# A change to a kernel

A Trainium2 kernel in raw Bass. Each change is traced through the code before it is run; then its result is given, and at the end why.

## The inputs

From the reference program:

~~~python
D_MODEL = 1024
BATCH = 1
SEQ = 512
DEPTH = 2
HEAD_DIM = 64
N_HEADS_MOBA = 8
N_HEADS_DIL = 8
N_HEADS_EVEN = N_HEADS_MOBA + N_HEADS_DIL
EVEN_WIDTH = N_HEADS_EVEN * HEAD_DIM
MOBA_BLOCK = 256
MOBA_TOPK = 3
MOBA_Q_CHUNK = 32
DIL_PAIRS = ((128, 1), (512, 4), (2048, 16))
N_HEADS_DIFF = 8
DIFF_HEAD_DIM = 64
DIFF_WIDTH = N_HEADS_DIFF * 2 * DIFF_HEAD_DIM
DIFF_Q_BLOCK = 128
DIFF_EPS = 1e-5
D_FF = 2816
CONV_WIDTH = 3
ROPE_THETA = 10000.0
NORM_EPS = 1e-6
N_EVEN = (DEPTH + 1) // 2
N_ODD = DEPTH // 2
f32 = jnp.float32
RET_HEADS = 4
RET_QK_DIM = 128
RET_V_DIM = 256
MLSTM_HEADS = 4
MLSTM_QK_DIM = 128
MLSTM_V_DIM = 256
CONV_WIDTH_2 = 4
CHUNK = 128
D_FF_2 = -(-8 * D_MODEL // (3 * 256)) * 256
ROPE_BASE = 10000.0
NORM_EPS_2 = 1e-5
DEEPNORM_ALPHA = (2 * DEPTH) ** 0.25
DEEPNORM_BETA = (8 * DEPTH) ** -0.25
RET_QK = RET_HEADS * RET_QK_DIM
RET_V = RET_HEADS * RET_V_DIM
ML_QK = MLSTM_HEADS * MLSTM_QK_DIM
ML_V = MLSTM_HEADS * MLSTM_V_DIM
def setup_inputs(seed=0):
    out = dict(first_inputs(seed))
    for name, value in second_inputs(seed + 1).items():
        if name != "x":
            out[name + "_2"] = value
    return out
def setup_inputs(seed=0):
    import zlib
    import numpy as np
    out = dict(_drawn_inputs(seed))
    spreads = {}
    factors = {'odd_lambda_q1': 3.726,
     'odd_lambda_k2': 8.0,
     'b_merge_2': 8.0,
     'conv_b_2': 8.0,
     'ret_norm_g_2': 36.179,
     'mlstm_norm_g_2': 34.876}
    for name, (base, spread) in spreads.items():
        noise = np.random.default_rng([zlib.crc32(name.encode()), seed]).standard_normal(out[name].shape)
        drawn = base * np.exp(spread * noise) if base else spread * noise
        out[name] = __import__('jax').numpy.asarray(drawn.astype(out[name].dtype))
    for name, factor in factors.items():
        out[name] = (out[name] * factor).astype(out[name].dtype)
    return out
~~~

## The kernel

This version passes the check below. Parts that the changes do not touch are left out, as marked.

~~~python
import math
from contextlib import ExitStack
import numpy as np
import concourse.bass as bass
from concourse import mybir
from concourse.alu_op_type import AluOpType as ALU
F32 = mybir.dt.float32
F32R = mybir.dt.float32r
BF16 = mybir.dt.bfloat16
ACT = mybir.ActivationFunctionType
AX_X = mybir.AxisListType.X
P = 128
S = 512
D = 1024
DT = D // P
# ... lines 16 to 29 left out
    at, out = 0, {}
# ... lines 31 to 48 left out
def weight_units():
    out = []
    def fm(name, layer, k, c0, c1):
        for c in range(c0, c1, 256):
            for k0 in range(0, k // P, 4):
                out.append((name, layer, k0, min(4, k // P - k0), c, 256))
    def tm(name, layer, k, c0, c1):
# ... lines 56 to 61 stand in the diff
            fm("ffn_w_up", layer, D, D_FF + c, D_FF + c + 256)
        fm("ffn_w_down", layer, D_FF, 0, D)
    fm("even_w_in", 0, D, 0, 2 * D)
    tm("even_w_in", 0, D, 2 * D, 3 * D)
    fm("even_w_out", 0, D, 0, D)
    ffn(0)
    fm("odd_w_qkv", 0, D, 0, 2 * D)
    tm("odd_w_qkv", 0, D, 2 * D, 3 * D)
    fm("odd_w_out", 0, D, 0, D)
# ... lines 71 to 77 stand in the diff
        fm("w_in_2", l, D, rg, rg + 1024)
        for c in range(0, D, 256):
            fm("w_in_2", l, D, ga + c, ga + c + 256)
            fm("w_proj_ret_2", l, D, c, c + 256)
        fm("w_in_2", l, D, mo, mo + 1024)
        for c in range(0, D, 256):
# ... lines 84 to 92 stand in the diff
SUMSQ, SUM, SPREAD, SPARE = 4, 5, 6, 7
ON_POOL = 6
K = 1024
UNITS = weight_units()
N_UNITS = len(UNITS)
# ... lines 98 to 100 left out
        self.make, self.sems, self.count, self.at, self.final = make, {}, {}, {}, False
# ... lines 102 to 107 left out
    def mark(self, flow, *keys, by=1):
        self.count[flow] = self.count.get(flow, 0) + by
        for key in keys:
            self.at[flow, key] = self.count[flow]
        return self.sem(flow), by
    def after(self, flow, key):
        value = self.at.get((flow, key), 0)
        assert value or not self.final, (flow, key)
        return self.sem(flow), value
class Counting:
    def matmul(self, *a, **k):
        return self
# ... lines 120 to 125 left out
    def wait_ge(self, sem, value):
        if value > self.passed.get(sem.name, 0):
            self.passed[sem.name] = value
            self.engine.wait_ge(sem, value)
class Memory:
    def __init__(self, nc, banks):
        self.banks = banks
        self.bank = [banks[:, b * S:(b + 1) * S] for b in range(8)]
# ... lines 134 to 136 left out
        at = lambda name, shape, dt, offset: nc.alloc_sbuf_tensor_at(name, shape, dt, offset=offset)
        self.x = at("x_resid", [P, DT, S], F32, base)
        self.h_hi = at("h_hi", [P, DT, S], F32R, h)
        self.h_lo = at("h_lo", [P, DT, S], F32R, h + 16 * K)
        self.raw = [at(f"w_raw{i}", [P, UNIT], F32, ring + 4 * K * i) for i in range(RAW)]
        self.w_hi = [at(f"w_hi{i}", [P, UNIT], F32R, ring + 4 * K * (RAW + i)) for i in range(HL)]
        self.w_lo = [at(f"w_lo{i}", [P, UNIT], F32R, ring + 4 * K * (RAW + HL + i)) for i in range(HL)]
        self.scr = [at(f"scratch{i}", [P, S], F32, big + 88 * K + 2 * K * i) for i in range(4)]
# ... lines 145 to 158 left out
        self.tally = small("diagonals", S)
# ... lines 160 to 162 left out
        for st in "ed":
# ... lines 164 to 207 left out
class Panels:
    def __init__(self, next_unit):
        self.next_unit, self.turn = next_unit, 0
    def fm(self, tiles, k_tiles, tile0=0, beside=None, in_third=None):
        for panel in range(tiles // 2):
            for _ in range(-(-k_tiles // 4)):
# ... lines 214 to 217 left out
                if in_third and panel == 2:
                    in_third()
                    in_third = None
# ... lines 221 to 224 left out
        for panel in range(2):
# ... lines 226 to 230 left out
        for _ in beside:
# ... lines 232 to 257 left out
def pe_program(e, fl, m):
    w = Once(e)
    mark, after, bank = fl.mark, fl.after, m.bank
    freed = [None] * 8
    at = {"unit": 0, "turn": 0}
    def bank_is_free(b):
        if freed[b]:
            w.wait_ge(*after(*freed[b]))
    def unit_is_split():
        u = at["unit"]
        at["unit"] += 1
        w.wait_ge(*after("w_hi", u))
# ... lines 270 to 277 stand in the diff
            kt = 0
            while kt < k_tiles:
                u = unit_is_split()
                nk = UNITS[u][3]
                wh = m.w_hi[u % HL][:, 0:nk * 256].rearrange("p (k c) -> p k c", k=nk)
                wl = m.w_lo[u % HL][:, 0:nk * 256].rearrange("p (k c) -> p k c", k=nk)
                if split_end and panel == tiles // 2 - 1 and kt + nk == k_tiles:
                    for j, b in enumerate(banks):
                        for k in range(nk):
                            for step, (wt, a) in enumerate(((wh, hi), (wh, lo), (wl, hi))):
                                mm = e.matmul(bank[b][:, :], wt[:, k, j * P:(j + 1) * P], a[:, kt + k, :],
                                              start=False, stop=k == nk - 1 and step == 2)
                        mm.then_inc(*mark("gemm", ("tile", st, f0 + j), *[("unit", u)] * j))
                    break
                for k in range(nk):
                    w.wait_ge(*after(ready[0], (ready[2], kt)))
                    w.wait_ge(*after(ready[1], (ready[2], kt)))
                    for step, (wt, a) in enumerate(((wh, hi), (wh, lo), (wl, hi))):
                        for j, b in enumerate(banks):
                            if kt == 0 and step == 0:
                                bank_is_free(b)
                            mm = e.matmul(bank[b][:, :], wt[:, k, j * P:(j + 1) * P], a[:, kt, :],
                                          start=kt == 0 and step == 0, stop=kt == k_tiles - 1 and step == 2)
                    kt += 1
                mm.then_inc(*mark("gemm", ("unit", u), *[("tile", st, f0 + j) for j in range(2) if kt == k_tiles]))
                if beside:
                    beside()
                    beside = None
                if in_third and panel == 2:
                    in_third()
                    in_third = None
            for j, b in enumerate(banks):
# ... lines 310 to 315 stand in the diff
                u = unit_is_split()
                wh = m.w_hi[u % HL][:, :].rearrange("p (k c) -> p k c", k=2)
                wl = m.w_lo[u % HL][:, :].rearrange("p (k c) -> p k c", k=2)
                for k in range(2):
                    kt = kt0 + k
                    w.wait_ge(*after(ready[0], (ready[2], kt)))
                    w.wait_ge(*after(ready[1], (ready[2], kt)))
                    for pair in ((0, 1), (2, 3)):
                        for step, (a, wt) in enumerate(((hi, wh), (lo, wh), (hi, wl))):
                            for t in pair:
                                if kt == 0 and step == 0:
                                    bank_is_free(t)
                                mm = e.matmul(bank[t][:, :], a[:, kt, t * P:(t + 1) * P], wt[:, k, :],
                                              start=kt == 0 and step == 0, stop=kt == DT - 1 and step == 2)
                                if step == 2 and kt == DT - 1:
                                    keys = [("tm", st, panel, t)] + [("unit", u)] * (t == 3)
                                    mm.then_inc(*mark("gemm", *keys))
                                    freed[t] = evacuated(panel, t)
                if kt != DT - 1:
                    mm.then_inc(*mark("gemm", ("unit", u)))
                next(beside, None)
        for _ in beside:
            pass
    def keep_clock(n):
        w.wait_ge(*after("masks", 0))
        bank_is_free(SPARE)
        for _ in range(n):
            e.matmul(bank[SPARE][:, :], m.ident_bf, m.causal_t_bf, start=True, stop=True)
    def sum_square(tile, first, last, *keys):
        w.wait_ge(*after("small_in", 2))
        bank_is_free(SUMSQ)
        for tb in range(TB):
# ... lines 348 to 357 stand in the diff
        sum_square(m.tally, True, False, (st, "tally"))
        for f in (6, 7):
            w.wait_ge(*after("squared", (st, f)))
            sum_square(m.scr[4 + f % 2], False, f == 7, (st, f))
        freed[SUMSQ] = ("root", st)
    def spread_columns(b, first):
        for tb in range(TB):
            mm = e.matmul(bank[b][:, tb * P:(tb + 1) * P], every_column(m.stats[:, first + tb:first + tb + 1]), m.ident[:, :],
                          start=tb == 0, stop=True, skip_group_check=True)
        return mm
    def spread_inverse(st):
        w.wait_ge(*after("r_col", st))
        bank_is_free(SPREAD)
        spread_columns(SPREAD, 208).then_inc(*mark("spread", st))
    def spread_for_products(st):
        spread_inverse(st)
        freed[SPREAD] = ("r_bc", st)
    def attention(st):
        q, k, v, prob, prob_t = m.q[st], m.k[st], m.v[st], m.prob[st], m.prob_t[st]
        results = 2 if st == "e" else 1
        turn = {"s": 0, "t": 0}
        def scores(g, i, score_banks=(0, 1, 2, 3)):
# ... lines 380 to 389 left out
            for c in range(2):
                p0 = c * HD
                e.matmul(bank[b[c]][:, 0:width], q[p0:p0 + HD, g, i * P:(i + 1) * P], k[p0:p0 + HD, g, 0:width],
                         start=st == "e", stop=True, skip_group_check=True).then_inc(*mark("scores", (st, g, i, c)))
# ... lines 394 to 420 left out
        def head_squares(n):
# ... lines 422 to 425 left out
            for tb in range(TB):
                mm = e.matmul(bank[b][:, tb:tb + 1], m.scr[4 + n % 2][:, tb * P:(tb + 1) * P], m.ones[:, 0:1],
                              start=tb == 0, stop=True, skip_group_check=True)
            mm.then_inc(*mark("headsq", n))
            freed[b] = ("head_sums", n)
        def finish_heads(f0, f1):
            yield
            for f in range(f0, f1):
# ... lines 434 to 436 left out
                w.wait_ge(*after("head_inv", f0))
# ... lines 438 to 447 left out
        ready = ("h_hi", "h_lo", st)
# ... lines 449 to 457 left out
        for what, g, i in attention_steps(st):
# ... lines 459 to 464 left out
            elif what == "head_squares":
                head_squares(g)
            elif what == "finish_some":
                next(finishing, None)
            elif what == "finish_next":
                for _ in finishing:
                    pass
                finishing = finish_heads(g, i)
        return lambda: [None for _ in finishing]
    def ffn(tag, st, conv):
# ... lines 475 to 480 stand in the diff
            gemm_fm("v" + tag, 2, DT, m.h_hi, m.h_lo, ready, lambda f: ("value_in", (tag, f)), 2 * panel)
# ... lines 482 to 488 stand in the diff
    for layer, st in enumerate("ed"):
# ... lines 490 to 525 stand in the diff
        ready = ("h_hi", "h_lo", st)
        def products(kind, h, score_banks, prepare_banks):
            if kind == "m":
                b = prepare_banks[h % 2]
                w.wait_ge(*after("row_max", L))
                w.wait_ge(*after("tables_in", "select" + L))
                bank_is_free(b)
                e.matmul(bank[b][:, :], m.select[:, h * P:(h + 1) * P], m.row[1][layer][0:NH2, :],
                         start=True, stop=True).then_inc(*mark("row_spread", (L, h)))
                freed[b] = ("gates", (L, h))
            yield
            if kind == "r":
                q_h, k_h = m.rq[layer][:, h, :], m.rk[layer][:, h, :]
                w.wait_ge(*after("roped", (L, h)))
                w.wait_ge(*after("roped", (L, NH2 + h)))
            else:
                q_h, k_h = m.mqk[layer][:, h, :], m.mqk[layer][:, NH2 + h, :]
                w.wait_ge(*after("mqk", (L, h)))
                w.wait_ge(*after("mqk", (L, NH2 + h)))
            for sb in range(TB):
                b, width = score_banks[sb % 2], (TB - sb) * P
                bank_is_free(b)
                e.matmul(bank[b][:, 0:width], k_h[:, sb * P:(sb + 1) * P], q_h[:, sb * P:S],
                         start=True, stop=True).then_inc(*mark("scores", (kind + L, h, sb)))
                freed[b] = ("weighted", (kind + L, h, sb))
                if sb % 2:
                    yield
        def outputs(kind, h):
# ... lines 554 to 562 left out
            for tb in range(TB):
                b = 4 + tb
                bank_is_free(b)
                for sb in range(tb + 1):
                    w.wait_ge(*after("weighted", (kind + L, h, sb)))
                    o = e.matmul(bank[b][:, 0:cols], sm[:, TRI[sb] + (tb - sb) * P:TRI[sb] + (tb - sb + 1) * P],
                                 v[:, sb, h * cols:(h + 1) * cols], start=sb == 0, stop=sb == tb)
                o.then_inc(*mark("outputs", (kind + L, h, tb)))
                freed[b] = ("out_row" if kind == "r" else "out_den", (kind + L, h, tb))
        def begin(kind):
            yield
            for h in range(2):
                yield from products(kind, h, (4, 5), (6, 7))
        def finish(kind):
            for h in range(NH2):
                coming = products(kind, h + 2, (0, 1), (2, 3)) if h + 2 < NH2 else iter(())
                next(coming, None)
# ... lines 580 to 586 stand in the diff
        bank_is_free(GB)
        for kt in range(DT):
            w.wait_ge(*after("x_shifted" if layer else "x_normed", (st, kt)))
            g = e.matmul(bank[GB][0:36, :], m.p("w_if" + L, kt * 36, 36), m.x[:, kt, :], start=kt == 0, stop=kt == DT - 1)
        g.then_inc(*mark("gate_rows", L))
        freed[GB] = ("row_z", L)
        gemm_fm("mqk" + L, DT, DT, m.h_hi, m.h_lo, ready, lambda f: ("mqk_copy", (L, f)))
        R = slice(0, NH2)
        w.wait_ge(*after("row_a", L))
        bank_is_free(6)
        for tb in range(TB):
            e.transpose(bank[6][:, tb * 4:tb * 4 + 4], m.row[2][layer][R, tb * P:(tb + 1) * P], m.ident[R, R])
        w.wait_ge(*after("row_floor", L))
        for tb in range(TB):
            t1 = e.transpose(bank[6][:, 16 + tb * 4:20 + tb * 4], m.row[0][layer][R, tb * P:(tb + 1) * P], m.ident[R, R])
        t1.then_inc(*mark("row_columns", L))
        freed[6] = ("floor", L)
# ... lines 604 to 623 left out
        for panel in range(DT // 2):
# ... lines 625 to 627 left out
        for panel in range(DT // 2):
            gemm_fm("gb" + L, 2, DT, m.h_hi, m.h_lo, ready, lambda f: ("merge_gate", ("m" + L, f)), 2 * panel)
            gemm_fm("pm" + L, 2, DT, m.z_hi[layer], m.z_lo[layer], ("z_hi", "z_lo", "m" + L), lambda f: ("merged_m", (L, f)), 2 * panel)
        gemm_fm("wo" + L, DT, DT, m.mix_hi[layer], m.mix_lo[layer], ("mix_hi", "mix_lo", L), lambda f: ("x_new", ("wo" + L, f)),
                in_third=lambda: centre("u" + L, "wo" + L), split_end=True)
# ... lines 633 to 636 left out
def act_program(e, fl, m, x_in):
    w = Once(e)
    mark, after, bank, scr, stats = fl.mark, fl.after, m.bank, m.scr, m.stats
    at = {"unit": 0, "split": 0}
    def split_unit():
        u = at["split"]
        if u < N_UNITS:
            n = UNITS[u][3] * UNITS[u][5]
            w.wait_ge(*after(f"raw_landed{u % RAW}", u))
            if u >= HL:
                w.wait_ge(*after("gemm", ("unit", u - HL)))
            e.activation(m.w_hi[u % HL][:, 0:n], m.raw[u % RAW][:, 0:n], ACT.Copy).then_inc(*mark("w_hi", u))
# ... lines 649 to 654 left out
    def square(st, f):
        if f == 0:
            e.activation(m.tally[:, :], m.x[:, 0, :], ACT.Square).then_inc(*mark("squared", (st, 0)))
            return
        if f >= 3:
            w.wait_ge(*after("tally", (st, f - 2)))
        e.activation(scr[4 + f % 2][:, :], m.x[:, f, :], ACT.Square).then_inc(*mark("squared", (st, f)))
    def root(st, eps, summed):
        w.wait_ge(*after("sumsq", summed))
        e.activation(stats[:, 208:212], bank[SUMSQ][:, 0:TB], ACT.Sqrt, bias=m.eps[:, eps:eps + 1],
                     scale=1.0 / D).then_inc(*mark("root", st))
# ... lines 666 to 670 left out
    def residual(gemm, st, k_tiles, gain, beside=None):
        for tiles in walk.fm(DT, k_tiles, beside=beside):
# ... lines 673 to 681 left out
    def attention(st):
# ... lines 683 to 744 left out
        turn = {"s": 0, "t": 0}
# ... lines 746 to 754 left out
        for _ in walk.fm(DT, DT):
# ... lines 756 to 760 left out
        for panel in walk.tm(early_scores()):
# ... lines 762 to 784 left out
        for f, _ in tiles:
            w.wait_ge(*after(made, (tag, f)))
            e.activation(m.hid_hi[int(tag)][:, f, :], scr[2 + f % 2][:, :], ACT.Copy).then_inc(*mark("hid_hi", (tag, f)))
    def conv_ffn(tag, st):
# ... lines 789 to 791 left out
        def gates(tiles):
# ... lines 793 to 797 left out
            for f, _ in tiles:
                w.wait_ge(*after("first_tap", (tag, f)))
                e.activation(scr[f % 2][:, :], scr[f % 2][:, :], ACT.Silu).then_inc(*mark("gate_act", (tag, f)))
        for panel in range(FT // 2):
            first = panel == 0
# ... lines 803 to 806 left out
            for tiles in walk.fm(2, DT, 2 * panel):
                for f, _ in tiles:
                    w.wait_ge(*after("value_in", (tag, f)))
# ... lines 810 to 813 left out
    def ffn(tag):
        for panel in range(FT // 2):
            for tiles in walk.fm(2, DT, 2 * panel):
                for f, b in tiles:
                    w.wait_ge(*after("gemm", ("tile", "g" + tag, f)))
                    if f >= 2:
                        w.wait_ge(*after("value_in", (tag, f - 2)))
                    e.activation(scr[f % 2][:, :], bank[b][:, :], ACT.Silu).then_inc(*mark("gate_act", (tag, f)))
            for tiles in walk.fm(2, DT, 2 * panel):
                hidden(tag, tiles, "value_in")
    def layer_norm(st, gemm, k_tiles, shift, split):
        def centre():
            load_root_table()
            w.wait_ge(*after("x_sum", st))
            e.activation(m.r_bc[:, :], bank[SUM][:, :], ACT.Copy, scale=-2.0 / D).then_inc(*mark("centre", st))
        def centred_square(f, s):
            e.activation(scr[s][:, :], m.x[:, f, :], ACT.Square).then_inc(*mark("centred_sq", (st, f)))
        for tiles in walk.fm(DT, k_tiles, in_third=centre):
            if tiles[0][0] == 4:
                for f in range(4):
                    w.wait_ge(*after("centred", (st, f)))
                    centred_square(f, f)
        for f in (4, 5):
            w.wait_ge(*after("x_new", (gemm, f)))
# ... lines 838 to 844 stand in the diff
        e.activation(stats[:, 216:220], bank[SPREAD][:, 0:TB], ACT.Square, scale=1.0 / D).then_inc(*mark("mean_sq", st))
        w.wait_ge(*after("var", st))
        e.activation(stats[:, 208:212], stats[:, 220:224], ACT.Sqrt, bias=m.eps[:, 1:2]).then_inc(*mark("root", st))
        if split:
            for f in range(DT):
                w.wait_ge(*after("x_normed", (st, f)))
                e.activation(m.h_hi[:, f, :], m.x[:, f, :], ACT.Identity, bias=m.p(shift, f)).then_inc(*mark("h_hi", (st, f)))
        for f in range(DT):
            w.wait_ge(*after("h_lo" if split else "x_normed", (st, f)))
            e.activation(m.x[:, f, :], m.x[:, f, :], ACT.Identity, bias=m.p(shift, f)).then_inc(*mark("x_shifted", (st, f)))
# ... lines 855 to 861 left out
    def outputs(kind, h):
        for tb in range(TB):
            c = h * TB + tb
            w.wait_ge(*after("outputs", (kind + L, h, tb)))
            e.activation(m.tm[kind][layer][:, tb, h * DV:(h + 1) * DV], bank[4 + tb][:, 0:DV],
                         ACT.Copy).then_inc(*mark("out_row", (kind + L, h, tb)))
            if kind == "m":
                e.activation(stats[:, 48 + c:49 + c], bank[4 + tb][:, DV:DV + 1],
                             ACT.Copy).then_inc(*mark("out_den", (kind + L, h, tb)))
# ... lines 871 to 895 left out
        for panel in range(DT // 2):
            for tiles in walk.fm(2, DT, 2 * panel):
                for f, b in tiles:
                    w.wait_ge(*after("gemm", ("tile", ("rg" if kind == "r" else "mo") + L, f)))
# ... lines 900 to 908 left out
        for tiles in walk.fm(2, DT, 2 * panel):
            for f, b in tiles:
                w.wait_ge(*after("gemm", ("tile", ("ga" if kind == "r" else "gb") + L, f)))
# ... lines 912 to 929 left out
    for n, st in enumerate("ed"):
# ... lines 931 to 938 left out
    for layer in range(DEPTH):
        L = str(layer)
        for tiles in walk.fm(DT, DT):
            for f, b in tiles:
                w.wait_ge(*after("gemm", ("tile", "qk" + L, f)))
# ... lines 944 to 947 left out
        for panel in walk.tm(iter(())):
# ... lines 949 to 955 left out
        z, _, a_row, _ = [t[layer] for t in m.row]
# ... lines 957 to 965 left out
        for tiles in walk.fm(DT, DT):
            for f, b in tiles:
                w.wait_ge(*after("gemm", ("tile", "mqk" + L, f)))
# ... lines 969 to 983 left out
        for panel in walk.tm(early_gates()):
# ... lines 985 to 992 left out
        for panel in range(DT // 2):
# ... lines 994 to 997 left out
        for panel in range(DT // 2):
# ... lines 999 to 1006 left out
def dve_program(e, fl, m):
    w = Once(e)
    mark, after, bank, scr, stats = fl.mark, fl.after, m.bank, m.scr, m.stats
    at = {"unit": 0, "split": 0}
    swapped = []
    def split_unit():
        u = at["split"]
        if u < N_UNITS:
            n = UNITS[u][3] * UNITS[u][5]
            w.wait_ge(*after("w_hi", u))
            e.tensor_tensor(m.w_lo[u % HL][:, 0:n], m.raw[u % RAW][:, 0:n], f32(m.w_hi[u % HL][:, 0:n]),
                            ALU.subtract).then_inc(*mark("w_lo", u))
            at["split"] += 1
    def next_unit():
        while at["split"] < min(at["unit"] + HL, N_UNITS):
            split_unit()
        at["unit"] += 1
    walk = Panels(next_unit)
    def inverse_root(st):
        r_col = stats[:, 208:212]
        w.wait_ge(*after("root", st))
        e.reciprocal(r_col, r_col).then_inc(*mark("r_col", st))
    def residual(gemm, st, k_tiles, gain=None, beside=None):
        for tiles in walk.fm(DT, k_tiles, beside=beside):
# ... lines 1031 to 1036 stand in the diff
    def centred_residual(gemm, st, k_tiles):
        def centre():
            w.wait_ge(*after("centre", st))
            for f in range(4):
                w.wait_ge(*after("x_new", (gemm, f)))
                e.tensor_tensor(m.x[:, f, :], m.x[:, f, :], m.r_bc[:, :], ALU.add).then_inc(*mark("centred", (st, f)))
# ... lines 1043 to 1049 stand in the diff
                    e.scalar_tensor_tensor(m.x[:, f, :], m.x[:, f, :], ALPHA, bank[b][:, :],
                                           ALU.mult, ALU.add).then_inc(*mark("x_new", (gemm, f)))
# ... lines 1052 to 1057 stand in the diff
                               ALU.mult, ALU.subtract).then_inc(*mark("h_lo", (st, f)))
    def add_swapped():
        for key, f, dst, sin in swapped:
            sw = scr[2 + f % 2]
            w.wait_ge(*after(f"halves_swapped{f % 2}", (key, f)))
            e.tensor_tensor(sw[:, :], sw[:, :], sin, ALU.mult).then_inc(*mark("sin", (key, f)))
            w.wait_ge(*after("sin", (key, f)))
            e.tensor_tensor(dst, dst, sw[:, :], ALU.add).then_inc(*mark("roped", (key, f)))
# ... lines 1066 to 1068 left out
        for f, _ in tiles:
# ... lines 1070 to 1073 left out
    def attention(st):
        q, k, v, prob, prob_t = m.q[st], m.k[st], m.v[st], m.prob[st], m.prob_t[st]
        results = 2 if st == "e" else 1
        def rope(key, dst, scale, beside, first):
            for tiles in walk.fm(DT, DT, beside=beside):
                if first:
                    first()
                    first = None
                for f, b in tiles:
                    w.wait_ge(*after("gemm", ("tile", key, f)))
# ... lines 1084 to 1091 left out
        def scores(g, i):
# ... lines 1093 to 1099 left out
            for c in range(2):
# ... lines 1101 to 1108 left out
                e.tensor_tensor_reduce(prob[n % len(prob)][:, TRQ[i]:TRQ[i] + width], bank[b][:, 0:width], m.mask_row(g, width),
                                       -1.0, 3e38, ALU.add, ALU.min, m.col(n, 0, i)).then_inc(*mark("neg_max", (st, n, i)))
# ... lines 1111 to 1126 left out
        def normalise(g, i):
# ... lines 1128 to 1133 left out
            else:
                e.scalar_tensor_tensor(p0, p1, m.col(n + 1, 2, i), p0, ALU.mult, ALU.add).then_inc(*mark("normed", (st, n, i)))
# ... lines 1136 to 1203 left out
        turn = {"s": 0, "t": 0}
# ... lines 1205 to 1212 left out
        for panel in walk.tm(early_scores()):
# ... lines 1214 to 1253 left out
            w.wait_ge(*after("gemm", ("tile", gemm + tag, f)))
# ... lines 1255 to 1261 left out
        for f, _ in tiles:
# ... lines 1263 to 1266 left out
        for panel in range(FT // 2):
# ... lines 1268 to 1271 left out
                scaled("value_in", tag, "v", st, tiles)
# ... lines 1273 to 1280 left out
        for panel in range(FT // 2):
# ... lines 1282 to 1285 left out
                    w.wait_ge(*after("gemm", ("tile", "v" + tag, f)))
# ... lines 1287 to 1293 left out
    def layer_norm(st, gain, shift, split):
        def recentre(f):
            e.tensor_tensor(m.x[:, f, :], m.x[:, f, :], bank[SUM][:, :], ALU.add).then_inc(*mark("recentred", (st, f)))
        w.wait_ge(*after("sumsq", (st, "squares")))
        w.wait_ge(*after("mean_sq", st))
        e.scalar_tensor_tensor(stats[:, 220:224], bank[SUMSQ][:, 0:TB], 1.0 / D, stats[:, 216:220],
                               ALU.mult, ALU.subtract).then_inc(*mark("var", st))
        inverse_root(st)
        w.wait_ge(*after("mean_row", st))
        recentre(0)
        recentre(1)
        w.wait_ge(*after("spread", st))
        for f in range(DT + 1):
            if f < DT:
                w.wait_ge(*after("recentred", (st, f)))
                e.scalar_tensor_tensor(m.x[:, f, :], m.x[:, f, :], m.p(gain, f), bank[SPREAD][:, :],
                                       ALU.mult, ALU.mult).then_inc(*mark("x_normed", (st, f)))
            if f < 6:
                recentre(f + 2)
            if f and split:
                g = f - 1
                w.wait_ge(*after("h_hi", (st, g)))
                e.scalar_tensor_tensor(m.h_lo[:, g, :], m.x[:, g, :], m.p(shift, g), f32(m.h_hi[:, g, :]),
                                       ALU.add, ALU.subtract).then_inc(*mark("h_lo", (st, g)))
# ... lines 1318 to 1324 left out
    def products(kind, h, score_banks, prepare_banks):
        if kind == "m":
            w.wait_ge(*after("row_spread", (L, h)))
            if h:
                w.wait_ge(*after("gates", (L, h - 1)))
            e.tensor_tensor(m.r_bc[:, :], bank[prepare_banks[h % 2]][:, :], m.causal_t_bf, ALU.add).then_inc(*mark("gate_mask", (L, h)))
        yield
        for sb in range(TB):
            width = (TB - sb) * P
            if kind == "r":
                sm, weights_t = m.sm_r[h % 2][layer], m.decay[layer][:, h, 0:width]
                w.wait_ge(*after("tables_in", ("decay", L)))
            else:
                sm, weights_t = m.sm_m[h % 2][layer], m.gates_t[layer][:, TRI[sb]:TRI[sb] + width]
                w.wait_ge(*after("gates", (L, h)))
            w.wait_ge(*after("scores", (kind + L, h, sb)))
            if h >= 2:
                w.wait_ge(*after("outputs", (kind + L, h - 2, TB - 1)))
            e.scalar_tensor_tensor(sm[:, TRI[sb]:TRI[sb] + width], bank[score_banks[sb % 2]][:, 0:width], DK ** -0.5, weights_t,
                                   ALU.mult, ALU.mult).then_inc(*mark("weighted", (kind + L, h, sb)))
            if sb % 2:
                yield
# ... lines 1347 to 1366 left out
    def normalise_heads(kind):
# ... lines 1368 to 1370 left out
        for c in range(NH2 * TB):
            h, tb = c // TB, c % TB
# ... lines 1373 to 1420 left out
        for panel in range(DT // 2):
# ... lines 1422 to 1426 left out
        for _ in walk.fm(2, DT, 2 * panel):
            pass
        for tiles in walk.fm(2, DT, 2 * panel):
            for f, b in tiles:
                w.wait_ge(*after("gemm", ("tile", "pr" + L, f)))
# ... lines 1432 to 1435 left out
        for _ in walk.fm(2, DT, 2 * panel):
            pass
        for tiles in walk.fm(2, DT, 2 * panel):
            for f, b in tiles:
                w.wait_ge(*after("gemm", ("tile", "pm" + L, f)))
# ... lines 1441 to 1462 left out
    for n, st in enumerate("ed"):
# ... lines 1464 to 1468 left out
    w.wait_ge(*after("spread", "r0"))
    for f in range(DT + 1):
        if f < DT:
            w.wait_ge(*after("x_new", ("dn1", f)))
            e.scalar_tensor_tensor(m.x[:, f, :], m.x[:, f, :], m.p("final_norm", f), bank[SPREAD][:, :],
                                   ALU.mult, ALU.mult).then_inc(*mark("x_normed", ("r0", f)))
        if f:
            g = f - 1
            w.wait_ge(*after("h_hi", ("r0", g)))
            e.tensor_tensor(m.h_lo[:, g, :], m.x[:, g, :], f32(m.h_hi[:, g, :]), ALU.subtract).then_inc(*mark("h_lo", ("r0", g)))
    for layer in range(DEPTH):
        L = str(layer)
        rope = m.rope2[layer]
        turned = lambda f: (m.rq if f < NH2 else m.rk)[layer][:, f % NH2, :]
        for tiles in walk.fm(DT, DT):
            times_cos(L, tiles, turned, rope, "rope_copy")
        for panel in walk.tm(begin("r")):
# ... lines 1486 to 1489 left out
        for tiles in walk.fm(DT, DT):
# ... lines 1491 to 1495 left out
        for panel in walk.tm(begin("m")):
# ... lines 1497 to 1508 left out
        e.tensor_tensor(stats[:, 32:48], stats[:, 0:32].rearrange("p (c two) -> p c two", two=2)[:, :, 1], wide,
                        ALU.add).then_inc(*mark("m_var", L))
        normalise_heads("m")
        gated("r")
        for panel in range(DT // 2):
            merge_ret(panel)
        gated("m")
        for panel in range(DT // 2):
            merge_mlstm(panel)
        centred_residual("wo" + L, "u" + L, DT)
        layer_norm("u" + L, "ln1_g" + L, "ln1_b" + L, True)
        ffn(str(2 + layer))
        centred_residual(f"dn{2 + layer}", "r" + str(layer + 1), FT)
        layer_norm("r" + str(layer + 1), "ln2_g" + L, "ln2_b" + L, layer < DEPTH - 1)
def pool_program(e, fl, m, params, tables):
    w = Once(e)
    mark, after, scr = fl.mark, fl.after, m.scr
    gains = PARAMS["subln"][0]
    def tally_squares(st):
        for f in range(1, ON_POOL):
            w.wait_ge(*after("squared", (st, f)))
# ... lines 1530 to 1557 stand in the diff
    e.dma_start(m.ident[:, :], table(tables, "ident")).then_inc(*mark("small_in", 1, by=16))
    e.dma_start(m.eps[:, :], table(tables, "eps")).then_inc(*mark("small_in", 2, by=16))
    for f in range(DT):
        w.wait_ge(*after(f"x_in{f}", 0))
    e.dma_start(m.masks_f32[:, :], table(tables, "masks")).then_inc(*mark("masks_in", 0, by=16))
    tally_squares("e")
    for n, st in enumerate("ed"):
        if n:
            w.wait_ge(*after("gemm", ("tile", "dn0", DT - 1)))
        e.dma_start(m.rope[st][:, :], table(tables, "rope64")).then_inc(*mark("tables_in", ("rope", st), by=16))
        if st == "e":
            w.wait_ge(*after("sumsq", ("e", 7)))
# ... lines 1570 to 1573 left out
        tally_squares("r0" if n else "d")
    for layer in range(DEPTH):
        L = str(layer)
        w.wait_ge(*after("gemm", ("tile", f"dn{1 + layer}", DT - 1)))
        e.dma_start(m.rope2[layer][:, :], table(tables, "rope128")).then_inc(*mark("tables_in", by=16))
        e.dma_start(m.decay[layer][:, :, :], table(tables, "decay")).then_inc(
# ... lines 1580 to 1587 stand in the diff
    at = {"unit": 0, "split": 3, "load": 0}
    def load_unit():
        u = at["load"]
        if u < N_UNITS:
            n = UNITS[u][3] * UNITS[u][5]
            if u >= RAW:
                w.wait_ge(*after("w_hi", u - RAW))
                w.wait_ge(*after("w_lo", u - RAW))
# ... lines 1596 to 1604 left out
    def swap(key, copied, half, before):
        for tiles in walk.fm(DT, DT):
            for f, _ in tiles:
# ... lines 1608 to 1613 left out
                for p0 in range(0, P, half):
                    p1 = p0 ^ half
                    d = e.dma_start(scr[2 + i][p0:p0 + half, :], scr[i][p1:p1 + half, :])
                    last = [(key, f)] if p0 + half == P else []
                    d.then_inc(*mark(f"halves_swapped{i}", *last, by=16))
    def through(tiles, k_tiles):
        for _ in walk.fm(tiles, k_tiles):
            pass
    for _ in range(2 * RAW):
        load_unit()
    for st in "ed":
        swap(st + "q", "rope_t", HD // 2, None)
        swap(st + "k", "rope_t", HD // 2, st + "q")
        for _ in walk.tm(iter(())):
# ... lines 1628 to 1631 left out
    for layer in range(DEPTH):
        swap(str(layer), "rope_copy", DK // 2, None)
        for _ in walk.tm(iter(())):
            pass
        through(DT, DT)
        for _ in walk.tm(iter(())):
            pass
        for _ in range(7):
# ... lines 1640 to 1648 left out
        m = Memory(nc, ctx.enter_context(nc.psum_tensor("banks", [P, 8 * S], F32)))
# ... lines 1650 to 1709 left out
    for name, layer, k0, nk, c, w in weight_units():
# ... lines 1711 to 1716 left out
    tiles = lambda v: v.reshape(-1, P).T
# ... lines 1718 to 1723 left out
        L = str(l)
# ... lines 1725 to 1748 left out
~~~

## The check

Each version is built for the chip and then run in the instruction-level simulator with its race detector on. The run must end, and the outputs must be finite and agree with the reference within bounds. A version can fail by a data race, a semaphore race, a deadlock, NaN or inf, wrong values, a read of memory that it has not written, or a refusal by the build. The simulator fills memory that was never written with NaN and refuses most reads of bytes that still belong to an earlier tile.

## Change 1, to the kernel above

~~~diff
--- before.py
+++ after.py
@@ -56,6 +56,8 @@
         for c in range(c0, c1, 512):
             for k0 in range(0, k // P, 2):
                 out.append((name, layer, k0, 2, c, 512))
+    def side_by_side(at):
+        out[at + 1], out[at + 2] = out[at + 2], out[at + 1]
     def ffn(layer):
         for c in range(0, D_FF, 256):
             fm("ffn_w_up", layer, D, c, c + 256)
@@ -71,7 +73,9 @@
     ffn(1)
     for l in range(2):
         rq, rv, rg, mqk, mv, mo, ga, gb = 0, 1024, 2048, 3072, 4096, 5120, 6152, 7176
+        beside_norm = len(out)
         fm("w_in_2", l, D, rq, rq + 1024)
+        side_by_side(beside_norm)
         tm("w_in_2", l, D, rv, rv + 1024)
         fm("w_in_2", l, D, mqk, mqk + 1024)
         tm("w_in_2", l, D, mv, mv + 1024)
@@ -84,9 +88,11 @@
             fm("w_in_2", l, D, gb + c, gb + c + 256)
             fm("w_proj_mlstm_2", l, D, c, c + 256)
         fm("w_out_2", l, D, 0, D)
+        beside_norm = len(out)
         for c in range(0, D_FF, 256):
             fm("w_gate_up_2", l, D, c, c + 256)
             fm("w_gate_up_2", l, D, D_FF + c, D_FF + c + 256)
+        side_by_side(beside_norm)
         fm("w_down_2", l, D_FF, 0, D)
     return out
 RAW, HL = 3, 4
@@ -270,8 +276,8 @@
         w.wait_ge(*after("w_lo", u))
         return u
     def gemm_fm(st, tiles, k_tiles, hi, lo, ready, evacuated, tile0=0, beside=None, after_panel=None,
-                in_third=None, split_end=False):
-        for panel in range(tiles // 2):
+                in_third=None, split_end=False, first=0):
+        for panel in range(first, tiles // 2):
             banks = [2 * (at["turn"] % 2), 2 * (at["turn"] % 2) + 1]
             at["turn"] += 1
             f0 = tile0 + 2 * panel
@@ -310,6 +316,34 @@
                 freed[b] = evacuated(f0 + j)
             if after_panel and panel == 0:
                 after_panel()
+    def gemm_two_panels(ready, panels):
+        banks = []
+        for _ in panels:
+            banks.append([2 * (at["turn"] % 2), 2 * (at["turn"] % 2) + 1])
+            at["turn"] += 1
+        def products(p, u, k, kt):
+            wh, wl = (t[u % HL][:, :].rearrange("p (k c) -> p k c", k=4) for t in (m.w_hi, m.w_lo))
+            for step, (wt, a) in enumerate(((wh, m.h_hi), (wh, m.h_lo), (wl, m.h_hi))):
+                w.wait_ge(*after(ready[step % 2], (ready[2], kt)))
+                for j, b in enumerate(banks[p]):
+                    if kt == 0 and step == 0:
+                        bank_is_free(b)
+                    mm = e.matmul(bank[b][:, :], wt[:, k, j * P:(j + 1) * P], a[:, kt, :],
+                                  start=kt == 0 and step == 0, stop=kt == DT - 1 and step == 2)
+            return mm
+        units = [unit_is_split(), unit_is_split()]
+        for k in range(4):
+            for p, u in enumerate(units):
+                mm = products(p, u, k, k)
+                if k == 3:
+                    mm.then_inc(*mark("gemm", ("unit", u)))
+        for p, (st, f0, evacuated) in enumerate(panels):
+            u = unit_is_split()
+            for k in range(4):
+                mm = products(p, u, k, 4 + k)
+            mm.then_inc(*mark("gemm", ("unit", u), ("tile", st, f0), ("tile", st, f0 + 1)))
+            for j, b in enumerate(banks[p]):
+                freed[b] = evacuated(f0 + j)
     def gemm_tm(st, hi, lo, ready, evacuated, beside):
         for panel in range(2):
             for kt0 in range(0, DT, 2):
@@ -348,10 +382,10 @@
             mm = e.matmul(bank[SUMSQ][:, tb:tb + 1], tile[:, tb * P:(tb + 1) * P], m.ones[:, 0:1],
                           start=first and tb == 0, stop=last, skip_group_check=True)
         mm.then_inc(*mark("sumsq", *keys))
-    def token_sums(b, tile, first, last):
+    def token_sums(b, tile):
         for tb in range(TB):
             mm = e.matmul(bank[b][:, tb:tb + 1], tile[:, tb * P:(tb + 1) * P], m.ones[:, 0:1],
-                          start=first and tb == 0, stop=last, skip_group_check=True)
+                          start=tb == 0, stop=True, skip_group_check=True)
         return mm
     def flush_squares(st):
         w.wait_ge(*after("tally", (st, ON_POOL - 1)))
@@ -475,6 +509,9 @@
         ready = ("h_hi", "h_lo", st)
         for panel in range(FT // 2):
             first = conv and panel == 0
+            if not conv and panel == 0:
+                gemm_two_panels(ready, [("g" + tag, 0, lambda f: ("gate_act", (tag, f))), ("v" + tag, 0, lambda f: ("value_in", (tag, f)))])
+                continue
             gemm_fm("g" + tag, 2, DT, m.h_hi, m.h_lo, ready, lambda f: ("gate_in" if conv else "gate_act", (tag, f)), 2 * panel,
                     beside=(lambda: flush_squares(st)) if first else None,
                     after_panel=(lambda: spread_for_products(st)) if first else None)
@@ -482,7 +519,7 @@
         gemm_fm("dn" + tag, DT, FT, m.hid_hi[int(tag)], m.hid_lo[int(tag)], ("hid_hi", "hid_lo", tag), lambda f: ("x_new", ("dn" + tag, f)),
                 in_third=None if conv else lambda: centre("r" + str(int(tag) - 1), "dn" + tag), split_end=tag != "0")
     def centre(st, gemm):
-        w.wait_ge(*after("tally", (gemm, 3)))
+        w.wait_ge(*after("x_tally", (gemm, 3)))
         bank_is_free(SUM)
         e.matmul(bank[SUM][:, :], m.ones[:, :], m.tally[:, :], start=True, stop=True).then_inc(*mark("x_sum", st))
         freed[SUM] = ("centre", st)
@@ -490,36 +527,36 @@
         rest = attention(st)
         gemm_fm(st + "o", DT, DT, m.o_hi[st], m.o_lo[st], ("o_hi", "o_lo", st), lambda f: ("x_new", (st + "o", f)), beside=rest)
         ffn(str(layer), f"f{layer}", True)
-    flush_squares("r0")
+    w.wait_ge(*after("six_added", "r0"))
+    bank_is_free(SUMSQ)
+    sum_square(m.tally, True, False, ("r0", "tally"))
+    keep_clock(2)
+    w.wait_ge(*after("squared", ("r0", 7)))
+    sum_square(m.scr[5], False, True, ("r0", 7))
+    freed[SUMSQ] = ("root", "r0")
     keep_clock(3)
     spread_inverse("r0")
     freed[SPREAD] = ("x_normed", ("r0", DT - 1))
     keep_clock(6)
     def layer_norm(st, gemm, clock_after):
-        w.wait_ge(*after("sq_pool", (st, 5)))
+        keep_clock(6)
+        w.wait_ge(*after("x_tally", (gemm, 7)))
+        bank_is_free(SPREAD)
+        token_sums(SPREAD, m.tally).then_inc(*mark("sumsq", (st, "sum")))
+        w.wait_ge(*after("sq_sum", (st, 7)))
         bank_is_free(SUMSQ)
-        token_sums(SUMSQ, m.scr[0], True, False)
-        w.wait_ge(*after("tally", (gemm, 6)))
-        bank_is_free(SPREAD)
-        token_sums(SPREAD, m.tally, True, False)
-        w.wait_ge(*after("centred_sq", (st, 6)))
-        token_sums(SUMSQ, m.scr[1], False, False)
-        w.wait_ge(*after("x_new", (gemm, 7)))
-        token_sums(SPREAD, m.x[:, 7, :], False, True).then_inc(*mark("sumsq", (st, "sum")))
-        keep_clock(1)
-        w.wait_ge(*after("centred_sq", (st, 7)))
-        token_sums(SUMSQ, m.scr[2], False, True).then_inc(*mark("sumsq", (st, "squares")))
+        token_sums(SUMSQ, m.scr[0]).then_inc(*mark("sumsq", (st, "squares")))
         freed[SUMSQ] = ("var", st)
         freed[SPREAD] = ("mean_sq", st)
         w.wait_ge(*after("mean", st))
         bank_is_free(SUM)
         spread_columns(SUM, 212).then_inc(*mark("mean_row", st))
         freed[SUM] = ("recentred", (st, DT - 1))
-        keep_clock(2)
+        keep_clock(1)
         spread_inverse(st)
         freed[SPREAD] = ("x_normed", (st, DT - 1))
         if clock_after:
-            keep_clock(6)
+            keep_clock(7)
     for layer in range(DEPTH):
         L = str(layer)
         st = "r" + L
@@ -580,7 +617,8 @@
                 outputs(kind, h)
                 for _ in coming:
                     pass
-        gemm_fm("qk" + L, DT, DT, m.h_hi, m.h_lo, ready, lambda f: ("rope_copy", (L, f)))
+        gemm_two_panels(ready, [("qk" + L, f0, lambda f: ("rope_copy", (L, f))) for f0 in (0, 2)])
+        gemm_fm("qk" + L, DT, DT, m.h_hi, m.h_lo, ready, lambda f: ("rope_copy", (L, f)), first=2)
         gemm_tm("rv" + L, m.h_hi, m.h_lo, ready, lambda panel, t: ("v_act" if t % 2 else "v_dve", (L, panel, t)), begin("r"))
         finish("r")
         GB = 7
@@ -838,7 +876,7 @@
             centred_square(f, f)
         for f in (6, 7):
             w.wait_ge(*after("x_new", (gemm, f)))
-            w.wait_ge(*after("sq_pool", (st, f - 5)))
+            w.wait_ge(*after("sq_sum", (st, f - 5)))
             centred_square(f, f - 5)
         w.wait_ge(*after("sumsq", (st, "sum")))
         e.activation(stats[:, 212:216], bank[SPREAD][:, 0:TB], ACT.Copy, scale=-1.0 / D).then_inc(*mark("mean", st))
@@ -1031,6 +1069,10 @@
             for f, b in tiles:
                 w.wait_ge(*after("gemm", ("tile", gemm, f)))
                 e.tensor_tensor(m.x[:, f, :], m.x[:, f, :], bank[b][:, :], ALU.add).then_inc(*mark("x_new", (gemm, f)))
+                if st == "r0" and f == 6:
+                    w.wait_ge(*after("squared", (st, 6)))
+                    w.wait_ge(*after("tally", (st, ON_POOL - 1)))
+                    e.tensor_tensor(m.tally[:, :], m.tally[:, :], scr[4][:, :], ALU.add).then_inc(*mark("six_added", st))
             if gain:
                 for f, _ in tiles:
                     low_part(st, f, gain)
@@ -1043,7 +1085,24 @@
             for f in range(4, DT):
                 e.scalar_tensor_tensor(m.x[:, f, :], m.x[:, f, :], ALPHA, m.r_bc[:, :],
                                        ALU.mult, ALU.add).then_inc(*mark("prepared", (st, f)))
+        def add_x(f, first=False):
+            w.wait_ge(*after("x_new", (gemm, f)))
+            if first:
+                if f == 5:
+                    w.wait_ge(*after("x_sum", st))
+            else:
+                w.wait_ge(*after("x_tally", (gemm, f - 1)))
+            e.tensor_tensor(m.tally[:, :], m.x[:, f - 1, :] if first else m.tally[:, :], m.x[:, f, :],
+                            ALU.add).then_inc(*mark("x_tally", (gemm, f)))
+        def add_square(f, s):
+            w.wait_ge(*after("centred_sq", (st, f)))
+            if f > 1:
+                w.wait_ge(*after("sq_sum", (st, f - 1)))
+            e.tensor_tensor(scr[0][:, :], scr[0][:, :], scr[s][:, :], ALU.add).then_inc(*mark("sq_sum", (st, f)))
         for tiles in walk.fm(DT, k_tiles, in_third=centre):
+            if tiles[0][0] == 6:
+                add_square(4, 4)
+                add_square(5, 5)
             for f, b in tiles:
                 w.wait_ge(*after("gemm", ("tile", gemm, f)))
                 if f < 4:
@@ -1052,6 +1111,15 @@
                 else:
                     w.wait_ge(*after("prepared", (st, f)))
                     e.tensor_tensor(m.x[:, f, :], m.x[:, f, :], bank[b][:, :], ALU.add).then_inc(*mark("x_new", (gemm, f)))
+                if f in (1, 5):
+                    add_x(f, first=True)
+                elif f > 1 and f != 4:
+                    add_x(f)
+                if f > 5:
+                    add_square(f, f - 5)
+            if tiles[0][0] == 4:
+                for f in (1, 2, 3):
+                    add_square(f, f)
     def low_part(st, f, gain):
         w.wait_ge(*after("h_hi", (st, f)))
         e.scalar_tensor_tensor(m.h_lo[:, f, :], m.x[:, f, :], m.p(gain, f), f32(m.h_hi[:, f, :]),
@@ -1530,28 +1598,6 @@
             if f > 1:
                 w.wait_ge(*after("tally", (st, f - 1)))
             e.tensor_tensor(m.tally[:, :], m.tally[:, :], scr[4 + f % 2][:, :], ALU.add).then_inc(*mark("tally", (st, f)))
-    def layer_norm(st, gemm):
-        for f in (1, 2, 3):
-            w.wait_ge(*after("x_new", (gemm, f)))
-            if f > 1:
-                w.wait_ge(*after("tally", (gemm, f - 1)))
-            e.tensor_tensor(m.tally[:, :], m.x[:, 0, :] if f == 1 else m.tally[:, :], m.x[:, f, :],
-                            ALU.add).then_inc(*mark("tally", (gemm, f)))
-        def add_square(f):
-            w.wait_ge(*after("centred_sq", (st, f)))
-            if f > 1:
-                w.wait_ge(*after("sq_pool", (st, f - 1)))
-            e.tensor_tensor(scr[0][:, :], scr[0][:, :], scr[f][:, :], ALU.add).then_inc(*mark("sq_pool", (st, f)))
-        for f in (1, 2, 3):
-            add_square(f)
-        w.wait_ge(*after("x_sum", st))
-        w.wait_ge(*after("x_new", (gemm, 5)))
-        e.tensor_tensor(m.tally[:, :], m.x[:, 4, :], m.x[:, 5, :], ALU.add).then_inc(*mark("tally", (gemm, 5)))
-        for f in (4, 5):
-            add_square(f)
-        w.wait_ge(*after("x_new", (gemm, 6)))
-        w.wait_ge(*after("tally", (gemm, 5)))
-        e.tensor_tensor(m.tally[:, :], m.tally[:, :], m.x[:, 6, :], ALU.add).then_inc(*mark("tally", (gemm, 6)))
     e.dma_start(m.par[:, 0:gains], params[:, 0:gains]).then_inc(*mark("gains_in", 0, by=16))
     e.dma_start(m.par[:, gains:], params[:, gains:]).then_inc(*mark("params_in", 0, by=16))
     e.dma_start(m.ones[:, :], table(tables, "ones")).then_inc(*mark("small_in", 0, by=16))
@@ -1580,8 +1626,6 @@
             *mark("tables_in", ("rope", L), ("decay", L), by=16))
         w.wait_ge(*after("headnorm", ("r" + L, NH2 * TB - 1)))
         e.dma_start(m.select, table(tables, "select")[0:NH2, :]).then_inc(*mark("tables_in", "select" + L, by=16))
-        layer_norm("u" + L, "wo" + L)
-        layer_norm("r" + str(layer + 1), f"dn{2 + layer}")
 def sp_program(e, fl, m, weights, y_out):
     w = Once(e)
     mark, after, scr = fl.mark, fl.after, m.scr
~~~

### Trace

1. Hunks in order.
 - `side_by_side`: swaps entries at+1 and at+2 of the weight unit list, for `w_in_2` rq and the first `w_gate_up_2` panel, both layers.
 - `gemm_fm` gains `first`. New `gemm_two_panels`: banks 0-3, `w_hi/w_lo` slots, `gemm` semaphore.
 - `token_sums`: one tile, `start=tb == 0, stop=True`.
 - `ffn` non-conv panel 0 and `qk` panels 0-1 use the new routine.
 - `centre` waits `x_tally`, not `tally`.
 - r0: `flush_squares` replaced by `six_added`, two `sum_square`, `keep_clock(2)`.
 - PE `layer_norm`: sums `tally` into SPREAD (6) and `scr[0]` into SUMSQ (4).
 - ACT squares 6, 7 wait `sq_sum`.
 - DVE: six_added in `residual`; `add_x`, `add_square` in `centred_residual`.
 - Pool `layer_norm` and its two calls removed.

2. Unit order. `fm` emits, per 256 columns, k0=0 then k0=4. From a: (c0,0),(c0,4),(c1,0),(c1,4); the swap gives (c0,0),(c1,0),(c0,4),(c1,4). `gemm_two_panels` takes a, a+1 for k 0-3 of panels 0, 1, then a+2 (panel 0, kt 4-7) and a+3 (panel 1). These agree. For the ffn the list is g,g,v,v with D=1024 (8 k tiles), so the swap gives g,v,g,v, and `panels` is [g, v]. The packing loop also iterates `weight_units()`. Each such unit has nk=4 and 256 columns, so `k=4` over the 1024-column slot is right (the tm view has k=2 of 512).

3. Accumulation in the two panels. Banks (0,1) and (2,3), or the reverse pair order; `turn` advances by 2. Start falls at kt=0 step 0 of each bank, stop at kt=7 step 2; a group open in another bank is not cleared, since the Trainium skill (PSUM) limits a `first_mm` clear to one bank. `ready[step % 2]`: step 0 h_hi, step 1 h_lo, step 2 h_hi, which matches the operand `a`. Then `first=2` gives f0=4 and 6, with no tile repeated. The `continue` in `ffn` skips both g and v for panel 0. Closed by that line.

4. Slots: can a walk block? ACT and DVE split up to unit+HL-1 before taking a unit. After the previous gemm (last unit a-1) units through a+2 are split. At the first call a+3 needs gemm unit a-1; at the second a+4 needs unit a, marked at `if k == 3`. Panel 0's tile needs only a, a+1, a+2. Its evacuation is reached with a+4 split. Panel 1 needs a+3. Then a+5 needs a+1, a+6 needs a+2, both marked without any evacuation in between. No cycle.

5. `tally` in `centred_residual`. f=1: x0+x1; f=2, 3 add, each after `x_tally` f-1. PE `centre` waits `("x_tally", 3)`. Does DVE reach that before it waits for `centre`? Yes: DVE emits f=3 in panel 1 and waits only in `in_third` of panel 2. f=4 adds nothing; f=5, `first`, writes x4+x5 after `x_sum`, so PE's read is over. f=6, 7 add. The earlier reader of tally before f=1 is PE; `x_new` f=1 follows a `gemm` tile that PE issued later, and the Trainium skill (TensorE) states matmuls complete in program order.

6. Is the sum right? ACT scales x_sum by -2/D, the mean of tiles 0-3 (512 features), and it is subtracted from those four; their sum becomes zero. x4..x7 then hold the whole remaining sum. Old: tally of 4, 5, 6 plus x7; new: tally of 4..7. Equal. In `token_sums` the start clears the bank's bits and columns 1-3 overwrite, so one tile with `stop=True` is sound.

7. Squares, panel 2. DVE, after evacuating 4 and 5, waits `centred_sq` 1, 2, 3. ACT emits these when its own panel 2 yields. Let b be that panel's last unit: DVE has waited `w_hi` b+3 before yielding, so ACT has already passed its splits. ACT needs only `centred`, emitted by DVE earlier. Proceeds. scr[0] square 0 precedes square 1 in the same count.

8. Squares, panel 3. Before evacuating 6, DVE waits `centred_sq` 4 and 5. ACT emits them after its loop ends; does that end need `x_new` 6? In the loop ACT only splits, which needs gemm units, and DVE has again seen those `w_hi`. `x_new` 4, 5 are done. So 4 and 5 come. Then DVE: x_new 6, x_tally 6, `add_square(6, 1)`; ACT square 6 waits x_new 6 and sq_sum 1, both earlier on DVE. Then x_new 7, and square 7 into scr[2] after sq_sum 2; `add_square(7, 2)`. No cycle. Slots s: 1, 2, 3, 4, 5, 1, 2 agree with ACT's `f - 5` and `centred_square(f, f)`.

9. PE `layer_norm`. `keep_clock(6)` writes bank 7 only, after `bank_is_free(SPARE)`. It waits x_tally 7, frees SPREAD, marks sumsq "sum"; waits sq_sum 7, marks "squares". ACT's mean waits "sum", DVE's var waits "squares" and mean_sq; DVE has left `centred_residual` by then. `recentre(0)` overwriting x follows "squares", which follows all squares and x reads. The next writers of scr[0..2] come after gemm tiles that follow h_hi/h_lo, later than these reads.

10. r0. DVE at f==6: x_new 6, then wait `squared` ("r0",6) and `tally` 5, then tally += scr[4]. ACT `square(6)` waits tally 4; Pool's `tally_squares` yields 4 and 5 from squares 4, 5. Could ACT wait x_new 7 before square 6? The body of ACT's `residual` (lines 673-681) is left out, so this one place is not settled; nothing printed makes it do so, and square writes per f. The DVE call passing "r0" is also left out. PE waits six_added, starts the bank-4 group with tally, adds scr[5] after squared 7. `keep_clock(2)` clears only bank 7. The key ("r0",7) is still marked; ("r0",6) vanishes, with no visible waiter. scr[5] square 7 waits tally 5.

11. Pool removal. Its waits went with it: at layer 1 Pool no longer passes x_new 6 or centred_sq 5 of dn2 before loading `rope2[1]` and `decay[1]`. In the old order those waits preceded the explicit wait on `("gemm", ("tile", "dn2", 7))`, which remains and orders the load after all PE reads of hid. Layer 0 starts behind the same kind of wait. The addresses are left out. On `tables_in`, select0 has been waited for by PE long before dn2, so a later DMA's increments cannot meet that wait. `tally` is now Pool's flow alone, `x_tally` and `sq_sum` DVE's alone.

12. Operand legality. New DVE adds are [128, 512] fp32 in SBUF, all starting at partition 0; no cross-quadrant pair. No dependency on Pool remains for `sq_pool`; every reader of it is replaced in the diff.

13. Weighing. No fault is found in the printed lines. The riskiest new accesses are DVE's blocking waits on ACT squares, closed by ACT's squares 4, 5 standing behind only its splits, and the six_added add, closed by the waits on squared 6 and tally 5. The residual doubt is ACT's unseen `residual` order, which would give a deadlock. The forecast is that the version passes.

Verdict before the run: it passes the check (chance of passing: 83 in 100).

### Result

The version passed the check. It also gave the right result on a Trainium2 chip.

## Why change 1 passed

A near version deadlocked:

~~~text
DeadlockException: Deadlock detected!
simulate(): machine quiescent with 15 timeline(s) still parked — deadlock:
  Core 0: ACT waits for PL, PL waits for DVE, DVE waits for ACT.
  Core 0: ACT is stuck at I-1999 (Activation, kernel.py:693): tally (Sem105) is 1 and must be >= 25. PL I-10126 (TensorTensor, kernel.py:1590) would add 1, but PL is stuck at it; 47 more instructions would add to it.
~~~

From that version to this one:

~~~diff
--- before.py
+++ after.py
@@ -520,5 +520,5 @@
                 in_third=None if conv else lambda: centre("r" + str(int(tag) - 1), "dn" + tag), split_end=tag != "0")
     def centre(st, gemm):
-        w.wait_ge(*after("tally", (gemm, 3)))
+        w.wait_ge(*after("x_tally", (gemm, 3)))
         bank_is_free(SUM)
         e.matmul(bank[SUM][:, :], m.ones[:, :], m.tally[:, :], start=True, stop=True).then_inc(*mark("x_sum", st))
@@ -528,5 +528,11 @@
         gemm_fm(st + "o", DT, DT, m.o_hi[st], m.o_lo[st], ("o_hi", "o_lo", st), lambda f: ("x_new", (st + "o", f)), beside=rest)
         ffn(str(layer), f"f{layer}", True)
-    flush_squares("r0")
+    w.wait_ge(*after("six_added", "r0"))
+    bank_is_free(SUMSQ)
+    sum_square(m.tally, True, False, ("r0", "tally"))
+    keep_clock(2)
+    w.wait_ge(*after("squared", ("r0", 7)))
+    sum_square(m.scr[5], False, True, ("r0", 7))
+    freed[SUMSQ] = ("root", "r0")
     keep_clock(3)
     spread_inverse("r0")
@@ -535,5 +541,5 @@
     def layer_norm(st, gemm, clock_after):
         keep_clock(6)
-        w.wait_ge(*after("tally", (gemm, 7)))
+        w.wait_ge(*after("x_tally", (gemm, 7)))
         bank_is_free(SPREAD)
         token_sums(SPREAD, m.tally).then_inc(*mark("sumsq", (st, "sum")))
@@ -1064,4 +1070,8 @@
                 w.wait_ge(*after("gemm", ("tile", gemm, f)))
                 e.tensor_tensor(m.x[:, f, :], m.x[:, f, :], bank[b][:, :], ALU.add).then_inc(*mark("x_new", (gemm, f)))
+                if st == "r0" and f == 6:
+                    w.wait_ge(*after("squared", (st, 6)))
+                    w.wait_ge(*after("tally", (st, ON_POOL - 1)))
+                    e.tensor_tensor(m.tally[:, :], m.tally[:, :], scr[4][:, :], ALU.add).then_inc(*mark("six_added", st))
             if gain:
                 for f, _ in tiles:
@@ -1082,7 +1092,7 @@
                     w.wait_ge(*after("x_sum", st))
             else:
-                w.wait_ge(*after("tally", (gemm, f - 1)))
+                w.wait_ge(*after("x_tally", (gemm, f - 1)))
             e.tensor_tensor(m.tally[:, :], m.x[:, f - 1, :] if first else m.tally[:, :], m.x[:, f, :],
-                            ALU.add).then_inc(*mark("tally", (gemm, f)))
+                            ALU.add).then_inc(*mark("x_tally", (gemm, f)))
         def add_square(f, s):
             w.wait_ge(*after("centred_sq", (st, f)))
~~~

The place where the change could most easily have broken is the split of the running sum between two engines. In the kernel before the change, Pool made every `tally` increment, so the build-time number from `self.count[flow]` followed the order of one queue. After it, DVE adds the x tiles, and for "r0" square 6 under its own mark `six_added`, while Pool still adds squares 1 to 5. `mark("x_tally", (gemm, f))`, with `after("x_tally", ...)` in `add_x`, `centre` and PE `layer_norm`, gives DVE its own semaphore, so `tally` again has one incrementer.

The near version marked both as `tally`. DVE makes 6 marks (f = 1, 2, 3, 5, 6, 7) in each of 4 `centred_residual` calls, 24 in all. ACT's requirement of 25 fits Pool's first mark being numbered after those 24. Pool runs first, so the semaphore stands at 1. ACT waits for 25. Pool's next add waits through `after("tally", (st, f - 1))`, which DVE's late increments would have to supply, and DVE waits for ACT. The message's 1 + 1 + 47 = 49 leaves 25 for Pool, five rounds of five; some of those calls are left out, so that split is inferred.

The rule comes from the counting in `mark`: one flow numbers marks in build order, which holds at run time only if the increments occur in that order.

The trace in hindsight. Step 11 decided it with "`tally` is now Pool's flow alone, `x_tally` and `sq_sum` DVE's alone", though it did not say what sharing would do, and step 13 ranked other accesses as riskiest. Recounted: the splits of step 4 (a+3 needs a-1, a+5 needs a+1), the scratch slots 1, 2, 3, 4, 5, 1, 2 of step 8, and the waits on tally 4 and 5 in step 10 all hold. Steps 10 and 11 rested on left-out lines: ACT's `residual` body, the DVE call with "r0", and the addresses. The pass settles the doubt about ACT's order in `residual` for the simulator, and the right result on a chip agrees.

To carry over. When work moves from one engine to another and its semaphore count is assigned at build time, check that each such flow still has a single incrementing engine, or that the increments are ordered at run time as they were numbered.
